# A change to a kernel

A Trainium2 kernel in Tile. Each change is traced through the code before it is run; then its result is given, and at the end why.

## The inputs

From the reference program:

~~~python
D_MODEL = 2048
BATCH = 1
SEQ = 256
DEPTH = 1
HEAD_DIM = 128
N_Q_HEADS = 8
N_KV_HEADS = 2
Q_GROUP = N_Q_HEADS // N_KV_HEADS
ATTN_W = N_Q_HEADS * HEAD_DIM
KV_W = N_KV_HEADS * HEAD_DIM
Q_BLOCK = 128
ROPE_AXIS_DIM = HEAD_DIM // 2
ROPE_THETA = 10000.0
GRID_W = 64
CONV_W = D_MODEL // 2
CONV_K = 3
OFF_Q = 0
OFF_K = OFF_Q + ATTN_W
OFF_V = OFF_K + KV_W
OFF_CH = OFF_V + KV_W
OFF_CB = OFF_CH + CONV_W
OFF_CC = OFF_CB + CONV_W
OFF_GA = OFF_CC + CONV_W
OFF_GC = OFF_GA + D_MODEL
W_IN = OFF_GC + D_MODEL
PEER_HEADS = 8
PEER_N_KEYS = 128
PEER_N_EXPERTS = PEER_N_KEYS * PEER_N_KEYS
PEER_DK = 256
PEER_HALF = PEER_DK // 2
PEER_TOPK = 16
PEER_CHUNK = 128
PLE_DIM = 256
EPS = 1e-6
N_HEADS = 16
HEAD_DIM_2 = D_MODEL // N_HEADS
N_KV_GROUPS = 4
GROUP_SIZE = N_HEADS // N_KV_GROUPS
Q_DIM = N_HEADS * HEAD_DIM_2
KV_DIM = N_KV_GROUPS * HEAD_DIM_2
CMP_LEN = 32
CMP_STRIDE = 16
SEL_BLOCK = 64
SEL_TOPN = 16
WINDOW = 512
Q_BLOCK_2 = 64
SSM_CH = D_MODEL
SSM_GROUP = 16
def setup_inputs(seed=0):
    out = dict(first_inputs(seed))
    for name, value in second_inputs(seed + 1).items():
        if name != "x":
            out[name + "_2"] = value
    return out
def setup_inputs(seed=0):
    import zlib
    import numpy as np
    out = dict(_drawn_inputs(seed))
    spreads = {}
    factors = {'g_q': 6.424,
     'g_k': 6.157,
     'g_ple': 6.447,
     'g_mix_2': 8.0,
     'pe_ck_2': 8.0,
     'pe_cv_2': 7.503,
     'a_re_2': 64.0,
     'a_im_2': 38.624,
     'log_dt_2': 49.064,
     'b_re_2': 55.752,
     'b_im_2': 53.944,
     'c_re_2': 54.504,
     'c_im_2': 56.408,
     'b_glu_2': 41.147,
     'g_mlp_2': 4.19,
     'g_final_2': 7.187}
    for name, (base, spread) in spreads.items():
        noise = np.random.default_rng([zlib.crc32(name.encode()), seed]).standard_normal(out[name].shape)
        drawn = base * np.exp(spread * noise) if base else spread * noise
        out[name] = __import__('jax').numpy.asarray(drawn.astype(out[name].dtype))
    for name, factor in factors.items():
        out[name] = (out[name] * factor).astype(out[name].dtype)
    return out
~~~

## The kernel

This version passes the check below. Parts that the changes do not touch are left out, as marked.

~~~python
import math
from collections import deque
from contextlib import ExitStack
import numpy as np
import concourse.bass as bass
import concourse.tile as tile
from concourse import mybir
F32 = mybir.dt.float32
# ... lines 9 to 14 stand in the diff
PSUM = bass.MemoryType.PSUM
DRAM = bass.MemoryType.DRAM
T = 256
D = 2048
KT = 16
EPS = 1e-6
JBS = [56, 40, 32]
NEG_BIG = -3.0e38
# ... lines 23 to 29 stand in the diff
def _blocks_f(w):
    k, m = w.shape
    return np.ascontiguousarray(w.reshape(k // 128, 128, m // 128, 128).transpose(2, 1, 0, 3)).reshape(m // 128, 128, k)
def _blocks_t(w, n=512):
    k, m = w.shape
# ... lines 35 to 37 left out
def layout(i):
# ... lines 39 to 48 left out
    ch, cb, cc = (_blocks_f(w[:, 1536 + 1024 * j:1536 + 1024 * (j + 1)]) for j in range(3))
    o["w_conv"] = np.stack([ch, cc, cb], axis=1).reshape(24, 128, 2048)
# ... lines 51 to 58 left out
    col = np.tile(np.arange(64), rows).astype(f)
    inv = (f(10000.0) ** (-np.arange(0, 64, 2, dtype=f) / f(64))).astype(f)
    ar, ac = row[:, None] * inv[None], col[:, None] * inv[None]
# ... lines 62 to 77 left out
    part = lambda c0, n: _blocks_f(w[:, c0:c0 + n])
# ... lines 79 to 110 left out
class K:
    def __init__(self, ctx, tc, I, out, dbg=None, NH=14):
        self.tc, self.nc, self.I, self.out, self.dbg = tc, tc.nc, I, out, dbg
        ep = lambda **k: ctx.enter_context(tc.tile_pool(**k))
        self.cst = ep(name="cst", bufs=1)
# ... lines 116 to 118 left out
        self.ps = ep(name="ps", bufs=1, space=PSUM)
        self.dr = ep(name="dr", bufs=1, space=DRAM)
        self.V = tc.nc.vector
        self.MM = tc.nc.tensor.matmul
        self.bg, self.lazy = deque(), deque()
        self.credit = 0.0
    def act(self, o, i, f=AF.Copy, **k):
        return self.nc.scalar.activation(o, i, f, **k)
    def h(self, shape, dt=F32, name="h"):
        return self.hp.tile(shape, dt, tag="H", name=name)
    LONG = ("rstd", "acc", "cond")
    NT = {"T0": 6, "T1": 4, "T2": 4, "A2": 2, "P2": 4, "S2": 2, "S1": 2, "pc": 2}
    OWN = {"uh": "A2", "p1": "P2", "p2": "P2", "hh": "P2", "ijT": "S2", "gT": "S1", "bp": "S2", "cp": "S1", "pc": "pc"}
    def t1(self, name, bufs=2, shape=(128, T), dt=F32):
        n = int(np.prod(shape[1:])) * 4
        if name in ("ca", "cb"):
            return self.tp.tile(list(shape), dt, tag=name, name=name, bufs=2 if name == "ca" else 3)
        if name in self.LONG:
            return self.tp.tile(list(shape), dt, tag=name, name=name, bufs=1)
        tag = self.OWN.get(name) or ("T0" if n <= 512 else "T1" if n <= 1024 else "T2")
        return self.tp.tile(list(shape), dt, tag=tag, name=name, bufs=self.NT[tag])
    def pst(self, name="ps"):
        return self.ps.tile([128, 2, T], F32, tag="ps", name=name, bufs=3)
    def pmt(self, name="pm"):
        return self.ps.tile([128, 512], F32, tag="pm", name=name, bufs=4)
    def dma(self, o, i):
        return self.nc.sync.dma_start(o, i)
    def task(self, cost, fn):
        self.bg.append((cost, fn))
    def later(self, cost, fn):
        self.lazy.append((cost, fn))
    def pop(self):
        cost, fn = (self.bg or self.lazy).popleft()
# ... lines 152 to 158 stand in the diff
        while self.bg or (both and self.lazy):
            self.pop()
        self.credit = max(self.credit, 0.0)
    def dma_w(self, o, i):
        return self.nc.sync.dma_start(o, i)
    def show(self, name, ap):
        if self.dbg and name in self.dbg:
            self.dma(self.dbg[name], ap)
    def const(self, name, shape=None, dt=F32):
        src = self.I[name]
        t = self.cst.tile(list(shape or src.shape), dt, name="c_" + name)
        self.dma(t, src)
        return t
    def x_out(self):
# ... lines 173 to 200 stand in the diff
        self.act(dst[:, 0], src)
        self.V.tensor_sub(dst[:, 1], src, dst[:, 0].bitcast(F32))
    def split_scaled(self, dst, src, scale):
        self.act(dst[:, 0], src, AF.Copy, scale=scale)
        self.V.scalar_tensor_tensor(dst[:, 1], src, scale, dst[:, 0].bitcast(F32), op0=OP.mult, op1=OP.subtract)
    def hl_alloc(self, nk, name="hl"):
        ts = []
        def get(k):
            while len(ts) <= k // 4:
                ts.append(self.h([128, 4, 2, T], F32R, name=name))
            return ts[k // 4][:, k % 4]
        return get
    def mm_f(self, ps, w, hl, nk, c0=0, k0=0, start=True, stop=True):
        for k in range(nk):
            hi, lo = w(c0 + k * 128, 128)
            x = hl(k0 + k)
            self.MM(ps, lhsT=hi, rhs=x, start=start and k == 0, stop=False, skip_group_check=True)
            self.MM(ps[:, 1], lhsT=lo, rhs=x[:, 0], start=False, stop=stop and k == nk - 1, skip_group_check=True)
    def gemm_f(self, src, hl, nk=KT):
# ... lines 220 to 225 stand in the diff
            self.act(a, ps[:, 0])
            if out is None:
# ... lines 228 to 245 stand in the diff
        for i, s in enumerate(srcs):
            self.nc.tensor.transpose(pm[:, i * 128:(i + 1) * 128], s, self.ident)
        self.act(dst, pm[:, :n * 128].rearrange("p (n t) -> p n t", n=n))
    def bcast_load(self, name, src_row, n, tile_=None):
        t = tile_ if tile_ is not None else self.cst.tile([128, n], F32, name=name)
        self.dma(t, bass.AP(tensor=src_row.tensor, offset=src_row.offset, ap=[[0, 128], [1, n]]))
        return t
    def setup(self):
        nc, V = self.nc, self.V
        self.x = [self.h([128, 8, T], F32, name="x") for _ in range(2)]
        self.xk = lambda k: self.x[k // 8][:, k % 8]
        self.ones = self.cst.tile([128, 128], F32, name="ones")
        V.memset(self.ones, 1.0)
        self.gcols = self.const("gcols")
# ... lines 260 to 280 stand in the diff
                kv = self.h([128, 2, 512], F32, "kv")
            pt = [self.pst("pt") for _ in range(2)]
            for kb in range(4):
                if c == 0:
                    xs = self.x[kb // 2][:, 4 * (kb % 2):4 * (kb % 2) + 4]
                    self.dma(xs, I["xT"][:, 4 * kb:4 * kb + 4])
                w = self.wload(I["w_qkv"][c * 4 + kb], pieces=2 if c == 0 else 1)
                for kk in range(4):
                    k = kb * 4 + kk
                    if c == 0:
# ... lines 291 to 300 stand in the diff
                act(rt, pm[:, :2])
            for tt in range(2):
                dst = kv[:, tt] if c == 2 else qz[:, tt, c * 512:(c + 1) * 512]
                act(dst, pt[tt].rearrange("p a b -> p (a b)"), AF.Copy, scale=rt[:, tt:tt + 1])
            if c == 0:
                self.dma(self.ada, I["b_ada"])
                hl = self.hl_alloc(KT, "hhl")
                for k in range(KT):
                    t = self.t1("cb", 3)
                    V.scalar_tensor_tensor(t, self.xk(k), self.g(0, k), rstd, op0=OP.mult, op1=OP.mult)
                    self.split(hl(k), t)
# ... lines 312 to 315 left out
                self.dma(rope, I["rope"])
# ... lines 317 to 325 left out
        ohl = self.hl_alloc(8, "ohl")
        rs = self.t1("rsh", 1, (128, 2, 10))
        def head_norm():
            ssq = self.t1("ssq", 1, (128, 2, 10))
            for tt in range(2):
# ... lines 331 to 337 stand in the diff
            z = src.rearrange("p (n d) -> p n d", n=n)
            V.tensor_mul(a, z, tab[:, tt, j][:, None, :].to_broadcast([128, n, 128]))
            for hf in range(2):
                for ax in range(2):
                    o = slice(ax * 64 + hf * 32, ax * 64 + hf * 32 + 32)
                    i = slice(ax * 64 + (1 - hf) * 32, ax * 64 + (1 - hf) * 32 + 32)
                    V.tensor_mul(b[:, :, o], z[:, :, i], tab[:, tt, j + 1, o][:, None, :].to_broadcast([128, n, 32]))
            V.tensor_add(a, a, b)
            V.tensor_mul(a, a, rs[:, tt, h0:h0 + n, None].to_broadcast([128, n, 128]))
# ... lines 347 to 351 left out
        def head(hd):
            g = hd // 4
            pm = self.pmt("psc").rearrange("p (a s) -> p a s", a=2)
            for qt in range(2):
                self.MM(pm[:, qt], lhsT=qT[:, hd, qt * 128:(qt + 1) * 128], rhs=kT[:, g], start=True, stop=True)
# ... lines 357 to 361 left out
            for qt in range(2):
                act(pr[:, qt], pm[:, qt], AF.Exp, bias=mx[:, qt:qt + 1], scale=sc, accum_out=sm[:, qt:qt + 1])
            V.reciprocal(sm, sm)
# ... lines 365 to 369 left out
            po = self.pmt("po")[:, :T]
            for sh in range(2):
                self.MM(po, lhsT=kv[:, sh, 256 + g * 128:256 + (g + 1) * 128], rhs=pT[:, sh], start=sh == 0, stop=sh == 1)
            self.split(ohl(hd), po)
        self.task(1.0, head_norm)
        for tt in range(2):
# ... lines 376 to 382 left out
        for m in range(8):
            a = self.comb(self.gemm_f(I["w_conv"][3 * m], hl))
            self.tick(2.0)
            b = self.comb(self.gemm_f(I["w_conv"][3 * m + 1], hl))
            self.tick(2.0)
# ... lines 388 to 392 left out
            act(c, up[:, 1:T + 1], AF.Copy, scale=convw[:, m, 1:2])
            V.scalar_tensor_tensor(c, up[:, 0:T], convw[:, m, 0:1], c, op0=OP.mult, op1=OP.add)
            V.scalar_tensor_tensor(c, up[:, 2:T + 2], convw[:, m, 2:3], c, op0=OP.mult, op1=OP.add)
            b = self.comb(self.gemm_f(I["w_conv"][3 * m + 2], hl))
            V.tensor_mul(c, c, b)
            self.split(chl(m), c)
            self.tick(1.0)
        mhl = self.hl_alloc(KT, "mhl")
        for m in range(KT):
            sg = []
            for j in range(2):
                s = self.comb(self.gemm_f(I["w_gate"][3 * m + j], hl))
                o = self.t1("sg", 3)
                act(o, s, AF.Sigmoid)
                sg.append(o)
                self.tick(1.2)
            w = self.wload(I["w_gate"][3 * m + 2])
            ys = []
            for j, src in enumerate((ohl, chl)):
                ps = self.pst()
                self.mm_f(ps, w, src, 8, c0=1024 * j)
                y = self.comb(ps)
                V.tensor_mul(sg[j], sg[j], y)
# ... lines 416 to 430 stand in the diff
        hi, lo = w(c0, n)
        for tt in range(2):
            o = pt[tt].rearrange("p a b -> p (a b)")[:, :n]
            s = slice(tt * 128, (tt + 1) * 128)
            self.MM(o, lhsT=x[:, 0, s], rhs=hi, start=start, stop=False, skip_group_check=True)
            self.MM(o, lhsT=x[:, 0, s], rhs=lo, start=False, stop=False, skip_group_check=True)
            self.MM(o, lhsT=x[:, 1, s], rhs=hi, start=False, stop=stop, skip_group_check=True)
# ... lines 438 to 445 stand in the diff
        self.dma(subk, I["subk"])
        sco = [self.h([128, 16, 128], F32, "sco") for _ in range(2)]
        pm = None
        for hp in range(16):
            o = self.comb(self.gemm_f(I["w_pq"][hp], qhl))
            q = self.t1("qp", 2)
            V.tensor_mul(q, o, rstd)
            if hp % 4 == 0:
                pm = [self.pmt("psc") for _ in range(2)]
            for tt in range(2):
                self.MM(pm[tt][:, hp % 4 * 128:(hp % 4 + 1) * 128], lhsT=q[:, tt * 128:(tt + 1) * 128], rhs=subk[:, hp], start=True, stop=True)
                if hp % 4 == 3:
                    act(sco[tt][:, hp - 3:hp + 1], pm[tt].rearrange("p (n d) -> p n d", n=4))
            t = self.t1("xg", 2)
            V.scalar_tensor_tensor(t, self.xk(hp), self.g(1, hp), rstd, op0=OP.mult, op1=OP.mult)
            self.split(uhl(hp), t)
            self.tick(1.0 if hp < 12 else 0.0)
        for tt in range(2):
# ... lines 464 to 467 left out
        for b, nb in enumerate(JBS):
            gel = []
            for j in range(nb):
                if j % 8 == 0:
                    gel.append(self.h([128, 8, T], F32, "gel"))
                o = self.comb(self.gemm_f(I["peer_u"][j0 + j], uhl))
                act(gel[j // 8][:, j % 8], o, AF.Gelu)
                self.tick(U_TICK[b > 0])
            if b == 0:
                self.flush()
                ya = [self.h([128, D], F32, "ya") for _ in range(2)]
            last = b == len(JBS) - 1
            for dh in range(2):
                pm = lambda: self.pmt("pv").rearrange("p (a b) -> p a b", a=2)
                pt = [self.pst("pv")] + [pm() if dh else self.pst("pv") for _ in range(2)] + [pm()]
                pt = [pt[:2], pt[2:]]
                for j in range(nb):
                    g = gel[j // 8][:, j % 8]
                    if dh == 0:
                        if j % 8 == 0:
                            gt = self.h([128, 16, 8, 16], F32, "gt")
                            self.dma(gt.rearrange("p c j t -> p c (j t)"),
# ... lines 490 to 493 left out
                    if j % 2 == 0:
                        w = self.wload(I["peer_v"][:, j0 + j:j0 + j + 2, dh * 1024:(dh + 1) * 1024],
                                       view=lambda d: d.rearrange("p (j c) -> p j c", j=2))
                    for tt in range(2):
                        s = slice(tt * 128, (tt + 1) * 128)
                        for part, ws in ((0, (0, 1)), (1, (0,))):
                            for wi in ws:
                                for dc in range(2):
                                    o = pt[tt][dc].rearrange("p a b -> p (a b)")
                                    self.MM(o, lhsT=hh[:, part, s], rhs=w(j % 2 * 1024 + dc * 512, 512)[wi],
                                            start=j == 0 and part == 0 and wi == 0,
                                            stop=j == nb - 1 and part == 1, skip_group_check=True)
                    self.tick(V_TICK[dh])
                    if last and dh and j == 12:
                        self.ple_load(0)
                with self.tc.high_priority(2 * PRI):
                    for tt in range(2):
                        for dc in range(2):
                            dst = ya[tt][:, dh * 1024 + dc * 512:dh * 1024 + (dc + 1) * 512]
                            src = pt[tt][dc].rearrange("p a b -> p (a b)")
                            if b == 0:
                                act(dst, src)
                            else:
# ... lines 517 to 524 stand in the diff
                    if dh:
                        self.flush()
                        self.ple_proj()
            if b == 0:
                self.queue_params()
            j0 += nb
        for i in range(2):
            self.show(f"x2_{i}", self.x[i])
    def x2_tile(self, m, ya):
        pm = self.pmt("px")
        for tt in range(2):
# ... lines 536 to 542 stand in the diff
        ij = self.t1("ijT", 1, (128, 2, T))
        ijg = [ij[:, 0], ij[:, 1], self.t1("gT")]
        self.gd = self.dr.tile([16, 128, 2048], F32, name="gd")
        B = [{}, {}]
        def alloc(tt):
# ... lines 548 to 550 left out
        def level1(tt, hp):
            sv, si = B[tt]["sv"], B[tt]["si"]
            src = sco[tt][:, hp]
            s2 = self.t1("s2", 2, (128, 128))
            V.max(sv[:, hp, 0:8], src)
            V.max_index(si[:, hp, 0:8], sv[:, hp, 0:8], src)
            V.match_replace(s2, sv[:, hp, 0:8], src, NEG_BIG)
            V.max(sv[:, hp, 8:16], s2)
            V.max_index(si[:, hp, 8:16], sv[:, hp, 8:16], s2)
        def cands(tt):
# ... lines 561 to 563 left out
            V.tensor_tensor(b["cand"], sv[:, 0::2, :, None].to_broadcast([128, 8, 16, 16]),
                            sv[:, 1::2, None, :].to_broadcast([128, 8, 16, 16]), op=OP.add)
            b["tv"] = self.t1("tv", 1, (128, 8, 16))
            b["tp"] = self.t1("tpo", 1, (128, 8, 16), U32)
        def level2(tt, hd):
            b = B[tt]
            tv, tp = b["tv"], b["tp"]
            src = b["cand"][:, hd].rearrange("p a b -> p (a b)")
            s2 = self.t1("s3", 2)
            V.max(tv[:, hd, 0:8], src)
            V.max_index(tp[:, hd, 0:8], tv[:, hd, 0:8], src)
            V.match_replace(s2, tv[:, hd, 0:8], src, NEG_BIG)
            V.max(tv[:, hd, 8:16], s2)
            V.max_index(tp[:, hd, 8:16], tv[:, hd, 8:16], s2)
        def softmax(tt):
# ... lines 579 to 581 left out
            V.tensor_tensor(tv, tv, mx[:, :, None].to_broadcast([128, 8, 16]), op=OP.subtract)
            act(tv, tv, AF.Exp)
            V.tensor_reduce(mx, tv, axis=AX.X, op=OP.add)
# ... lines 585 to 610 left out
        gs = {}
# ... lines 612 to 643 left out
    def queue_ada(self, j0, j1, fin):
        V, I, act = self.V, self.I, self.act
        box = {}
# ... lines 647 to 650 left out
        def gemv(kq, j):
# ... lines 652 to 654 left out
            for e in range(4):
                v = w[:, e * 512:(e + 1) * 512]
                V.scalar_tensor_tensor(v, v, 1.0, box["c"], op0=OP.mult, op1=OP.mult, accum_out=s[:, e:e + 1])
            V.tensor_add(self.ada[:, 4 * j:4 * j + 4], self.ada[:, 4 * j:4 * j + 4], s)
        def scale(e):
            s = self.ada[:, 48 * e + 16:48 * e + 32]
            V.scalar_tensor_tensor(self.gs[:, e], s, 1.0, self.gcols[:, 3 + e], op0=OP.add, op1=OP.mult)
        for kq in range(4):
            self.later(0.1, lambda kq=kq: start(kq))
            for j in range(j0, j1):
                self.later(2.5, lambda kq=kq, j=j: gemv(kq, j))
        if fin is not None:
            self.later(0.3, lambda: scale(fin))
    def ple_load(self, half):
        V, I, act = self.V, self.I, self.act
        if half == 0:
            pT = self.t1("pT", 2, (128, 2, T))
            self.dma(pT, I["pT"])
            self.php = [self.t1("php", 1, (128, 2, T), F32R) for _ in range(2)]
            for k in range(2):
                self.split(self.php[k], pT[:, k])
            self.plp = []
        wp = self.h([128, 8, 2, 128], F32, "wp")
        self.dma(wp.rearrange("p a b c -> p (a b c)"), I["w_ple"][half])
        self.wq = [self.h([128, 8, 2, 128], F32R, "wq") for _ in range(2)]
        act(self.wq[0], wp)
        V.tensor_sub(self.wq[1], wp, self.wq[0].bitcast(F32))
    def ple_proj(self):
        self.plp.append(self.h([128, 8, T], F32, "plp"))
        for m in range(0, 8, 2):
            pm = self.pst("pp")
            for e in range(2):
                for k in range(2):
                    wh, wl = (w[:, m + e, k] for w in self.wq)
                    x = self.php[k]
                    for n, (w, xx) in enumerate(((wl, x[:, 0]), (wh, x[:, 1]), (wh, x[:, 0]))):
                        self.MM(pm[:, e], lhsT=w, rhs=xx, start=k == 0 and n == 0, stop=k == 1 and n == 2, skip_group_check=True)
            self.act(self.plp[-1][:, m:m + 2], pm)
# ... lines 693 to 713 stand in the diff
    def queue_params(self):
        nc, V, I, act = self.nc, self.V, self.I, self.act
        self.s5m = self.cst.tile([128, 64], F32, name="s5m")
        self.s5k = self.cst.tile([128, 2, 64], F32, name="s5k")
        self.ed = self.dr.tile([KT, 128, 4, 512], F32, name="ed")
        box = {}
        def start():
            t = self.h([128, 2, 16, 64], F32, "pw")
            box["pw"] = t[:, 0].rearrange("p (c l) n -> p c l n", c=2)
            self.scr = lambda n: t[:, 1, 8 * (n[0] == "g") + int(n[1])]
        def params():
            prm = self.t1("prm", 1, (128, 3, 64))
            self.dma(prm, I["s5p"])
            pw = box["pw"]
# ... lines 728 to 742 left out
            V.reciprocal(den, den)
            V.tensor_scalar(lr, lr, -1.0, None, op0=OP.add)
# ... lines 745 to 747 left out
            V.tensor_mul(self.s5k[:, 0], a, den)
# ... lines 749 to 751 left out
            V.tensor_mul(self.s5k[:, 1], a, den)
        def powers():
            pw = box["pw"]
# ... lines 755 to 762 left out
        def table(p0):
            S = {}
            def low():
# ... lines 766 to 770 left out
                for l in range(6):
                    n = 1 << l
                    for c in range(2):
                        V.tensor_tensor(uv[:, c, :, :, :n], e[:, :, :, :n],
                                        box["pw"][:, c, l, p0:p0 + 2, None, None].to_broadcast([128, 2, 2, n]), op=OP.mult)
                    V.tensor_sub(e[:, :, 0, n:2 * n], uv[:, 0, :, 0, :n], uv[:, 1, :, 1, :n])
                    V.tensor_add(e[:, :, 1, n:2 * n], uv[:, 0, :, 1, :n], uv[:, 1, :, 0, :n])
            def scale(l):
                n = 1 << l
                for q in range(2):
                    act(S["uv"][:, 0, q, :, :n], S["e"][:, q, :, :n], AF.Copy, scale=box["pw"][:, 1, l, p0 + q:p0 + q + 1])
            def add(l):
                n = 1 << l
                e, uv = S["e"], S["uv"]
                for q in range(2):
                    pr = box["pw"][:, 0, l, p0 + q:p0 + q + 1]
                    for c, op in ((0, OP.subtract), (1, OP.add)):
                        V.scalar_tensor_tensor(e[:, q, c, n:2 * n], e[:, q, c, :n], pr, uv[:, 0, q, 1 - c, :n], op0=OP.mult, op1=op)
                if l == 7:
                    self.dma(self.ed[p0 // 4, :, p0 % 4:p0 % 4 + 2], S["t"][:, 0].rearrange("p (q x) -> p q x", q=2))
            return low, scale, add
        self.later(0.1, start)
        self.later(8.0, params)
# ... lines 794 to 809 stand in the diff
        for p0 in range(0, 66, 2):
            if prev:
                self.later(0.6, lambda t=prev: (t[2](6), t[1](7)))
            cur = table(p0) if p0 < 64 else None
            if cur:
                self.later(1.9, lambda t=cur: (t[0](), t[1](6)))
            if prev:
                self.later(0.9, lambda t=prev: t[2](7))
            prev = cur
    def s5_exp(self, out, x):
        V = self.V
# ... lines 821 to 824 left out
        V.tensor_scalar(n, c, 1.4426950408889634, magic, op0=OP.mult, op1=OP.add)
        V.tensor_scalar(n, n, magic, None, op0=OP.subtract)
        V.scalar_tensor_tensor(r, n, -0.693359375, c, op0=OP.mult, op1=OP.add)
        V.scalar_tensor_tensor(r, n, 2.12194440054690583e-4, r, op0=OP.mult, op1=OP.add)
        co = [1.0 / math.factorial(k) for k in range(9)]
        V.tensor_scalar(p, r, co[8], co[7], op0=OP.mult, op1=OP.add)
        for k in range(6, -1, -1):
            V.tensor_mul(p, p, r)
            V.tensor_scalar(p, p, co[k], None, op0=OP.add)
        V.tensor_scalar(n1, n, 0.5, magic, op0=OP.mult, op1=OP.add)
        V.tensor_scalar(n1, n1, magic, None, op0=OP.subtract)
        V.tensor_sub(n, n, n1)
        for e in (n1, n):
            i = t("e5").bitcast(mybir.dt.int32)
            V.tensor_scalar(e, e, 127.0, 8388608.0, op0=OP.add, op1=OP.mult)
# ... lines 840 to 842 left out
    def s5_sincos(self, so, co, th):
        V = self.V
# ... lines 845 to 847 left out
        V.tensor_scalar(k, th, 2.0 / math.pi, magic, op0=OP.mult, op1=OP.add)
        V.tensor_scalar(k, k, magic, None, op0=OP.subtract)
        rest, first = math.pi / 2, True
        for bits in (8, 8, 8, 8, 24):
# ... lines 852 to 854 left out
            V.scalar_tensor_tensor(r, k, -piece, th if first else r, op0=OP.mult, op1=OP.add)
            first = False
        V.tensor_mul(z, r, r)
        V.tensor_scalar(s, z, 2.7557319e-6, -1.9841270e-4, op0=OP.mult, op1=OP.add)
        for cf in (8.3333333e-3, -1.6666667e-1):
            V.tensor_mul(s, s, z)
            V.tensor_scalar(s, s, cf, None, op0=OP.add)
# ... lines 862 to 864 left out
        V.tensor_scalar(c, z, -2.7557319e-7, 2.4801587e-5, op0=OP.mult, op1=OP.add)
        for cf in (-1.3888889e-3, 4.1666667e-2, -0.5):
            V.tensor_mul(c, c, z)
            V.tensor_scalar(c, c, cf, None, op0=OP.add)
        V.tensor_mul(c, c, z)
        V.tensor_scalar(c, c, 1.0, None, op0=OP.add)
        V.tensor_scalar(q, k, 0.25, -0.375, op0=OP.mult, op1=OP.add)
        V.tensor_scalar(q, q, magic, None, op0=OP.add)
        V.tensor_scalar(q, q, magic, None, op0=OP.subtract)
        V.scalar_tensor_tensor(q, q, -4.0, k, op0=OP.mult, op1=OP.add)
        V.tensor_scalar(od, q, 1.0, None, op0=OP.is_equal)
        V.tensor_scalar(w, q, 3.0, None, op0=OP.is_equal)
        V.tensor_add(od, od, w)
        ev = k
        V.tensor_scalar(ev, od, -1.0, 1.0, op0=OP.mult, op1=OP.add)
# ... lines 880 to 886 left out
        V.tensor_scalar(w, w, 1.0, None, op0=OP.add)
        V.tensor_mul(so, r, w)
        V.tensor_scalar(w, q, 1.0, None, op0=OP.is_equal)
        V.tensor_scalar(z, q, 2.0, None, op0=OP.is_equal)
        V.tensor_add(w, w, z)
        V.tensor_scalar(w, w, -2.0, 1.0, op0=OP.mult, op1=OP.add)
# ... lines 893 to 906 stand in the diff
    def s5_stages(self, kt, u, ys):
        nc, V, I, act = self.nc, self.V, self.I, self.act
        uh = self.t1("uh", 2, (128, 2, T), F32R)
        self.split(uh, u)
        act(ys(kt), u, AF.Copy, scale=self.g(7, kt))
        et = self.h([128, 4, 2, T], F32, "et2")
        self.dma(et.rearrange("p q c t -> p q (c t)"), self.ed[kt])
        b = self.t1("b", 2, (128, 2, 128))
        self.dma(b, I["s5b"][kt])
        m = self.t1("bp", 2, (128, 2, 2, 128), F32R)
        bp = [m[:, j] for j in range(2)]
        cp = self.t1("cp", 2, (128, 4, 2, 32))
        self.dma(cp.rearrange("p q r n -> p (q r n)"), self.cd[kt])
# ... lines 920 to 922 left out
        def inputs(q):
            rows = slice(32 * q, 32 * q + 32)
            pb = S[q] = self.pmt("pb").rearrange("p (c t) -> p c t", c=2)
            for r in range(2):
                for n, (i, j) in enumerate(((0, 0), (0, 1), (1, 0))):
                    self.MM(pb[:, r], lhsT=bp[i][rows, r], rhs=uh[rows, j], start=n == 0, stop=n == 2)
        def scan(q):
            pb, e, g = S[q], et[:, q], 4 * kt + q
            er, ei = (e[:, j:j + 1, :].to_broadcast([128, 2, T]) for j in range(2))
# ... lines 932 to 937 left out
            for r in range(2):
                V.tensor_tensor_scan(p1[:, r], self.s5m[:, g:g + 1].to_broadcast([128, T]), p1[:, r], 0.0, op0=OP.mult, op1=OP.add)
# ... lines 940 to 944 left out
        def outputs(q):
            if q == 0:
                S["py"] = self.ps.tile([128, T], F32, tag="py", name="py", bufs=1)
# ... lines 948 to 951 left out
                V.tensor_add(y, y, S["py"])
                act(y, y, AF.Gelu_apprx_tanh)
        return inputs, scan, outputs
    def compress(self, kcv):
        nc, V, I, act = self.nc, self.V, self.I, self.act
# ... lines 957 to 959 left out
        def stage(e, lh):
# ... lines 961 to 970 left out
            for l in range(16):
                o = 16 * lh
                bl = self.t1("bl", 4, (128, 4, 15))
                src = kcv[:, 4 * e:4 * e + 4, o + l:o + l + 225:16]
# ... lines 975 to 991 left out
        V, act = self.V, self.act
# ... lines 993 to 995 left out
        pm = self.pmt("psc")
# ... lines 997 to 1006 left out
        V.tensor_reduce(mx, v, axis=AX.X, op=OP.max)
        V.tensor_tensor(v, v, bc(mx), op=OP.subtract)
        act(v, v, AF.Exp)
        V.tensor_tensor(v, v, self.cmask[:, 1, :, None, :].to_broadcast([128, 2, 4, 15]), op=OP.mult)
        V.tensor_reduce(mx, v, axis=AX.X, op=OP.add)
# ... lines 1012 to 1014 left out
        V.tensor_tensor(v, v, bc(mx), op=OP.mult)
        return pc
    def nsa_stages(self, qh, ksw, vsw, vc, pc, gn):
        nc, V, act = self.nc, self.V, self.act
# ... lines 1019 to 1021 left out
        def scores(hd, br):
            q, kt = qh(hd), ksw[:, 4 * br + hd // 4]
# ... lines 1024 to 1064 left out
    def block2_mix(self):
        nc, V, I, act = self.nc, self.V, self.I, self.act
        hl = self.norm_mod(0, "u1")
# ... lines 1068 to 1071 left out
        ys = lambda m: yt[m // 8][:, m % 8]
        kcv = self.h([128, 8, T], F32, "kcv")
# ... lines 1074 to 1094 left out
        def gates():
            ps = self.pst()
# ... lines 1097 to 1116 left out
        def gb(m):
            def go():
                if m % 8 == 0:
                    sgb.append(self.h([128, 8, T], F32, "sgb"))
                o = self.comb(self.gemm_f(I["w2_gb"][m], hl))
                act(sgb[m // 8][:, m % 8], o, AF.Sigmoid)
            return go
        work = [fm(I["w2_kcv"], m, kcv[:, m]) for m in range(8)]
# ... lines 1125 to 1134 left out
        for i, w in enumerate(work):
            if n < KT and len(blocks) >= U_STEP * n:
                blocks.append(("u", n))
                n += 1
            pos.append(len(blocks))
            blocks.append(("w", w))
        at = [[] for _ in range(len(blocks) + 1)]
        def put(t, fn):
            at[min(int(t), len(blocks))].append((t, fn))
        box = {}
        kc, vc, cst = self.compress(kcv)
        for j, fn in enumerate(cst):
# ... lines 1147 to 1151 left out
        for j, (h, br) in enumerate(steps):
# ... lines 1153 to 1156 left out
            put(t + 1, lambda h=h, br=br: pr(h, br))
            put(t + 2, lambda h=h, br=br: va(h, br))
            t += NSA_STEP
        st5 = {}
        for p in range(64):
# ... lines 1162 to 1176 stand in the diff
        yhl = self.hl_alloc(KT, "yhl")
        for k in range(KT):
            self.split(yhl(k), ys(k))
        mhl = self.hl_alloc(KT, "m2")
        for m in range(KT):
            y = ys(m)
            V.tensor_mul(y, y, sgb[m // 8][:, m % 8])
            o = self.comb(self.gemm_f(I["w_glu"][m], yhl))
            act(o, o, AF.Sigmoid, bias=self.g(6, m))
# ... lines 1186 to 1216 stand in the diff
                for e in range(2):
                    self.mm_f(ps, self.wload(I["w_down"][m, 2 * half + e]), rl, KT, k0=16 * e, start=e == 0, stop=e == 1)
# ... lines 1219 to 1232 stand in the diff
        self.peer()
        self.ple()
        self.block2_mix()
        self.mlp()
def build(tc, I, out, dbg=None):
    with ExitStack() as ctx:
        K(ctx, tc, I, out, dbg).run()
def kernel(**inputs):
# ... lines 1241 to 1244 left out
    aps = {n: nc.dram_tensor("in_" + n, v.shape, mybir.dt.from_np(v.dtype), kind="ExternalInput").ap()
# ... lines 1246 to 1251 left out
    return np.ascontiguousarray(y.transpose(2, 1, 0)).reshape(1, T, D)
~~~

## The check

Each version is built for the chip and then run in the instruction-level simulator with its race detector on. The run must end, and the outputs must be finite and agree with the reference within bounds. A version can fail by a data race, a semaphore race, a deadlock, NaN or inf, wrong values, a read of memory that it has not written, or a refusal by the build. The simulator fills memory that was never written with NaN and refuses most reads of bytes that still belong to an earlier tile. Tile gives a tile its slot at its first write; tiles of one tag take their slots in the order in which the code first writes them, while other ready work may be reordered; a deadlock over slots is found when the kernel is built. The race detector takes semaphore waits and drains, with what follows from them, as order. Queue order serves between TensorE's matmuls and transposes, except in the row-tile case below; on another engine it does not order a compute instruction's write after an earlier compute instruction's read, whatever the distance. It also counts as data races, when nothing orders them, two engines on one PSUM bank and 32-partition quadrant, reads included; two matmuls from different row tiles of one tiling mode into one bank and quadrant; and two Pool instructions in which different Q7 cores both read or both write the same 16 partitions, the cores being counted from each operand's start partition. A wait on an engine's compute instruction covers its earlier compute instructions. Most reads of SBUF or PSUM bytes last written under another tensor's name are refused, padding included.

## Change 1, to the kernel above

~~~diff
--- before.py
+++ after.py
@@ -9,6 +9,7 @@
 F32R = mybir.dt.float32r
 BF16 = mybir.dt.bfloat16
 U32 = mybir.dt.uint32
+I32 = mybir.dt.int32
 AF = mybir.ActivationFunctionType
 OP = mybir.AluOpType
 AX = mybir.AxisListType
@@ -23,7 +24,8 @@
 PRI = 5000
 U_STEP = 5.1
 NSA_STEP = 1.4
-GLU_TICK = 1.6
+GLU_TICK = 1.4
+MLP_TICK = 1.5
 LAZY_TICK = 1.7
 U_TICK = (3.3, 1.2)
 V_TICK = (0.4, 0.6)
@@ -152,7 +154,10 @@
         self.credit -= cost
         fn()
     def tick(self, us):
-        self.credit = min(self.credit + (us if self.bg else min(us, LAZY_TICK)), 8.0)
+        if self.bg:
+            self.credit = min(self.credit + us, 8.0)
+        elif self.lazy:
+            self.credit = min(self.credit + min(us, LAZY_TICK), max(2.6, self.lazy[0][0]))
         while (self.bg or self.lazy) and self.credit >= 0.5 * (self.bg or self.lazy)[0][0]:
             self.pop()
     def flush(self, both=False):
@@ -173,28 +178,32 @@
         self.xd = self.dr.tile([128, KT, T], F32, name="xd")
         for i in range(2):
             self.dma(self.xd[:, 8 * i:8 * i + 8], self.x[i])
-    def x_in(self):
-        self.x = [self.h([128, 8, T], F32, name="x") for _ in range(2)]
-        for i in range(2):
-            self.dma(self.x[i], self.xd[:, 8 * i:8 * i + 8])
-    def wload(self, src, cols=2048, view=None, pieces=1):
+    def x_in(self, i):
+        self.x = (self.x if i else []) + [self.h([128, 8, T], F32, name="x")]
+        self.dma(self.x[i], self.xd[:, 8 * i:8 * i + 8])
+    def wload(self, src, cols=2048, view=None, pieces=1, later=False):
         w = self.st.tile([128, 2048], F32, tag="w", name="w", bufs=3)
         dst = w[:, :cols]
         for i in range(pieces):
             n = cols // pieces
             self.dma_w(view(dst) if view else dst[:, i * n:(i + 1) * n], src if pieces == 1 else src[:, i * n:(i + 1) * n])
-        parts = []
-        for c in range(0, cols, 1024):
+        parts = {}
+        def part(e):
+            c = 1024 * e
             n = min(1024, cols - c)
             wh = self.st.tile([128, 1024], F32R, tag="wh", name="wh", bufs=3)
             wl = self.st.tile([128, 1024], F32R, tag="wl", name="wl", bufs=3)
             with self.tc.high_priority(PRI):
                 self.act(wh[:, :n], w[:, c:c + n])
                 self.V.tensor_sub(wl[:, :n], w[:, c:c + n], wh[:, :n].bitcast(F32))
-            parts.append((wh, wl))
+            parts[e] = wh, wl
+        for e in range(0 if later else -(-cols // 1024)):
+            part(e)
         def get(c0, n):
-            h, l = parts[c0 // 1024]
-            c = c0 % 1024
+            e, c = c0 // 1024, c0 % 1024
+            if e not in parts:
+                part(e)
+            h, l = parts[e]
             return h[:, c:c + n], l[:, c:c + n]
         return get
     def split(self, dst, src):
@@ -220,6 +229,13 @@
         ps = self.pst()
         self.mm_f(ps, self.wload(src), hl, nk)
         return ps
+    def gemm_group(self, srcs, hl):
+        pss = [self.pst() for _ in srcs]
+        ws = [self.wload(src, later=True) for src in srcs]
+        for e in range(2):
+            for ps, w in zip(pss, ws):
+                self.mm_f(ps, w, hl, 8, c0=1024 * e, k0=8 * e, start=e == 0, stop=e == 1)
+        return pss
     def comb(self, ps, out=None):
         with self.tc.high_priority(2 * PRI):
             a = self.t1("ca")
@@ -228,18 +244,6 @@
                 out = self.t1("cb", 3)
             self.V.tensor_add(out, ps[:, 1], a)
         return out
-    def rsqrt(self, out, src, scale, shape):
-        ms = self.t1("rq0", 1, shape)
-        r = self.t1("rq1", 1, shape)
-        t = self.t1("rq2", 1, shape)
-        V = self.V
-        V.tensor_scalar(ms, src, scale, EPS, op0=OP.mult, op1=OP.add)
-        self.act(t, ms, AF.Sqrt)
-        V.reciprocal(r, t)
-        V.tensor_mul(t, r, r)
-        V.tensor_mul(t, t, ms)
-        V.tensor_scalar(t, t, -0.5, 1.5, op0=OP.mult, op1=OP.add)
-        V.tensor_mul(out, r, t)
     def transpose4(self, dst, srcs):
         pm = self.pmt("pt")
         n = len(srcs)
@@ -260,21 +264,52 @@
         self.g = lambda n, k: self.gcols[:, n, k:k + 1]
         self.ada = self.cst.tile([128, 96], F32, name="ada")
         self.gs = self.cst.tile([128, 2, KT], F32, name="gs2")
-    def sumsq(self, acc, k, first):
-        sq = acc if first else self.t1("sq", 2)
+    def sumsq(self, k):
+        if k == 0:
+            self.acc = [self.t1("acc")]
+        sq = self.acc[0] if k == 0 else self.t1("sq", 2)
         self.act(sq, self.xk(k), AF.Square)
-        if not first:
-            self.V.tensor_add(acc, acc, sq)
-    def rstd_from(self, acc, out):
-        pm = self.pmt("pss")
-        self.MM(pm[:, :T], lhsT=self.ones, rhs=acc, start=True, stop=True)
-        self.rsqrt(out, pm[:, :T], 1.0 / D, (128, T))
+        if k == KT - 1:
+            self.acc.append(sq)
+        elif k:
+            self.V.tensor_add(self.acc[0], self.acc[0], sq)
+    def inv_sqrt(self, ms, out):
+        V = self.V
+        shape = list(ms.shape)
+        r, h, t = (self.t1(n, 1, shape) for n in ("rq1", "rq2", "rq3"))
+        V.tensor_scalar(r.bitcast(I32), ms.bitcast(I32), -0.5, 1597463007.0, op0=OP.mult, op1=OP.add)
+        V.tensor_mul(h, ms, r)
+        V.tensor_mul(h, h, r)
+        V.tensor_scalar(t, h, 0.375, -1.25, op0=OP.mult, op1=OP.add)
+        V.tensor_mul(t, t, h)
+        V.scalar_tensor_tensor(r, t, 1.875, r, op0=OP.add, op1=OP.mult)
+        V.tensor_mul(h, ms, r)
+        V.tensor_mul(h, h, r)
+        V.scalar_tensor_tensor(out, h, -3.0, r, op0=OP.add, op1=OP.mult)
+    def rstd_row(self):
+        V = self.V
+        with self.tc.high_priority(2 * PRI):
+            pm = self.pmt("pss")
+            for n, a in enumerate(self.acc):
+                for tt in range(2):
+                    self.MM(pm[:, 2 * n + tt:2 * n + tt + 1], lhsT=a[:, tt * 128:(tt + 1) * 128], rhs=self.ones[:, :1], start=True, stop=True)
+            ms, col = self.t1("rq0", 1, (128, 2)), self.t1("rt", 1, (128, 2))
+            V.tensor_scalar(ms, pm[:, :2], 1.0 / D, EPS, op0=OP.mult, op1=OP.add)
+            V.scalar_tensor_tensor(ms, pm[:, 2:4], 1.0 / D, ms, op0=OP.mult, op1=OP.add)
+            self.inv_sqrt(ms, col)
+            pm = self.pmt("pss")[:, :T]
+            for tt in range(2):
+                self.MM(pm[:, tt * 128:(tt + 1) * 128], lhsT=col[:, tt:tt + 1].to_broadcast([128, 128]), rhs=self.ident, start=True, stop=True)
+            rstd = self.t1("rstd", 1)
+            self.act(rstd, pm, AF.Copy, scale=-0.5)
+        return rstd
+    def scaled(self, m, g):
+        if m == 0:
+            self.xg = [self.h([128, 8, T], F32, "xg") for _ in range(2)]
+        self.act(self.xg[m // 8][:, m % 8], self.xk(m), AF.Copy, scale=g)
     def mixer(self):
         nc, V, I, act = self.nc, self.V, self.I, self.act
         xhl = self.hl_alloc(KT, "xhl")
-        acc = self.t1("acc", 1)
-        rstd = self.t1("rstd", 1)
-        rt = self.cst.tile([128, 2], F32, name="rt")
         qz = self.h([128, 2, 1024], F32, "qz")
         for c in range(3):
             if c == 2:
@@ -291,10 +326,11 @@
                         self.split_scaled(xhl(k), self.xk(k), self.g(0, k))
                     self.mm_t(pt, w, kk * 512, 512, xhl(k), k == 0, k == KT - 1)
                     if c == 0:
-                        self.sumsq(acc, k, k == 0)
+                        self.sumsq(k)
             if c == 0:
                 self.ident = self.const("ident")
-                self.rstd_from(acc, rstd)
+                rstd = self.rstd_row()
+                rt = self.cst.tile([128, 2], F32, name="rt")
                 pm = self.pmt("prt")
                 for tt in range(2):
                     self.MM(pm[:, tt:tt + 1], lhsT=rstd[0:1, tt * 128:(tt + 1) * 128], rhs=self.ones[0:1, 0:1], start=True, stop=True)
@@ -331,7 +367,9 @@
                 for hd in range(10):
                     src = qz[:, tt, hd * 128:(hd + 1) * 128] if hd < 8 else kv[:, tt, (hd - 8) * 128:(hd - 7) * 128]
                     act(self.t1("junk", 2, (128, 128)), src, AF.Square, accum_out=ssq[:, tt, hd:hd + 1])
-            self.rsqrt(rs, ssq, 1.0 / 128, (128, 2, 10))
+            V.tensor_scalar(ssq, ssq, 1.0 / 128, EPS, op0=OP.mult, op1=OP.add)
+            self.inv_sqrt(ssq, rs)
+            V.tensor_scalar(rs, rs, -0.5, None, op0=OP.mult)
         def rotate(tt, src, n, j, h0):
             ab = self.h([128, 2, n, 128], F32, "rab")
             a, b = ab[:, 0], ab[:, 1]
@@ -416,15 +454,13 @@
             V.tensor_add(sg[0], sg[0], sg[1])
             self.split(mhl(m), sg[0])
             self.tick(0.8)
-        acc = self.t1("acc", 1)
         qhl = self.qhl = self.hl_alloc(KT, "qhl")
         for m in range(KT):
             o = self.comb(self.gemm_f(I["w_out1"][m], mhl))
             V.tensor_add(self.xk(m), self.xk(m), o)
-            self.sumsq(acc, m, m == 0)
+            self.sumsq(m)
             self.split_scaled(qhl(m), self.xk(m), self.g(1, m))
             self.tick(1.2 if m < 12 else 0.0)
-        self.acc = acc
         for i in range(2):
             self.show(f"x1_{i}", self.x[i])
     def mm_t(self, pt, w, c0, n, x, start, stop):
@@ -438,8 +474,7 @@
     def peer(self):
         nc, V, I, act = self.nc, self.V, self.I, self.act
         qhl = self.qhl
-        rstd = self.t1("rstd", 1)
-        self.rstd_from(self.acc, rstd)
+        rstd = self.rstd_row()
         uhl = self.hl_alloc(KT, "uhl")
         self.x_out()
         subk = self.h([128, 16, 128], F32, "subk")
@@ -517,8 +552,8 @@
                                 V.tensor_add(dst, dst, src)
                 if last:
                     if dh == 0:
-                        self.x_in()
-                        self.acc = self.t1("acc", 1)
+                        self.x_in(0)
+                        self.x_in(1)
                         self.xhl = self.hl_alloc(KT, "xhl")
                     for m in range(8 * dh, 8 * dh + 8):
                         self.task(1.5, lambda m=m: self.x2_tile(m, ya))
@@ -536,7 +571,7 @@
             self.nc.tensor.transpose(pm[:, tt * 128:(tt + 1) * 128], ya[tt][:, m * 128:(m + 1) * 128], self.ident)
         self.V.tensor_add(self.xk(m), self.xk(m), pm[:, :T])
         self.split_scaled(self.xhl(m), self.xk(m), self.g(2, m))
-        self.sumsq(self.acc, m, m == 0)
+        self.sumsq(m)
     def queue_choice(self, sco):
         nc, V, I, act = self.nc, self.V, self.I, self.act
         iota = self.const("iota")
@@ -693,21 +728,20 @@
     def ple(self):
         nc, V, I, act = self.nc, self.V, self.I, self.act
         xhl = self.xhl
-        rstd = self.t1("rstd", 1)
-        self.rstd_from(self.acc, rstd)
-        acc = self.t1("acc", 1)
+        first = self.gemm_group([I["w_pg"][m] for m in range(2)], xhl)
+        rstd = self.rstd_row()
+        self.ple_load(1)
         for m in range(KT):
-            if m == 1:
-                self.ple_load(1)
+            if m == 5:
                 self.ple_proj()
-            o = self.comb(self.gemm_f(I["w_pg"][m], xhl))
+            o = self.comb(first[m] if m < 2 else self.gemm_f(I["w_pg"][m], xhl))
             V.tensor_mul(o, o, rstd)
             act(o, o, AF.Sigmoid)
             V.tensor_mul(o, o, self.plp[m // 8][:, m % 8])
             V.tensor_add(self.xk(m), self.xk(m), o)
-            self.sumsq(acc, m, m == 0)
+            self.sumsq(m)
+            self.scaled(m, self.gs[:, 0, m:m + 1])
             self.tick(1.0)
-        self.acc = acc
         self.flush(True)
         for i in range(2):
             self.show(f"x3_{i}", self.x[i])
@@ -794,16 +828,19 @@
         self.later(4.0, powers)
         self.cd = self.dr.tile([KT, 128, 256], F32, name="cd")
         def outputs(kt):
-            c = self.t1("c", 2, (128, 4, 2, 32))
-            self.dma(c, I["s5c"][kt])
-            cp = self.t1("cpw", 2, (128, 4, 2, 32))
-            ct = self.t1("ct", 2, (128, 4, 2, 32))
-            kk = [self.s5k[:, j, 4 * kt:4 * kt + 4, None, None].to_broadcast([128, 4, 2, 32]) for j in range(2)]
-            V.tensor_tensor(cp, c, kk[0], op=OP.mult)
-            V.tensor_tensor(ct, c, kk[1], op=OP.mult)
-            V.tensor_sub(cp[:, :, 0], cp[:, :, 0], ct[:, :, 1])
-            V.scalar_tensor_tensor(cp[:, :, 1], cp[:, :, 1], -1.0, ct[:, :, 0], op0=OP.mult, op1=OP.subtract)
-            self.dma(self.cd[kt], cp.rearrange("p q r n -> p (q r n)"))
+            c = box["c"]
+            if kt < KT - 1:
+                load(kt + 1)
+            t = self.t1("cpw", 2, (128, 2, 4, 2, 32))
+            for j in range(2):
+                V.tensor_tensor(t[:, j], c, self.s5k[:, j, 4 * kt:4 * kt + 4, None, None].to_broadcast([128, 4, 2, 32]), op=OP.mult)
+            V.tensor_sub(t[:, 0, :, 0], t[:, 0, :, 0], t[:, 1, :, 1])
+            V.scalar_tensor_tensor(t[:, 0, :, 1], t[:, 0, :, 1], -1.0, t[:, 1, :, 0], op0=OP.mult, op1=OP.subtract)
+            self.dma(self.cd[kt], t[:, 0].rearrange("p q r n -> p (q r n)"))
+        def load(kt):
+            box["c"] = self.t1("c", 2, (128, 4, 2, 32))
+            self.dma(box["c"], I["s5c"][kt])
+        self.later(0.0, lambda: load(0))
         for kt in range(KT):
             self.later(1.2, lambda kt=kt: outputs(kt))
         prev = None
@@ -893,14 +930,16 @@
         V.tensor_mul(co, s, w)
     def norm_mod(self, e, name):
         V = self.V
-        rstd = self.t1("rstd", 1)
-        self.rstd_from(self.acc, rstd)
+        rstd = self.rstd_row()
         hl = self.hl_alloc(KT, name)
         for k in range(KT):
-            t = self.t1("cb", 3)
-            V.scalar_tensor_tensor(t, self.xk(k), self.gs[:, e, k:k + 1], rstd, op0=OP.mult, op1=OP.mult)
+            xg = self.xg[k // 8]
+            n = {0: 2, 2: 2}.get(k, 4 if k % 4 == 0 else 0)
+            if n:
+                xn = xg[:, k % 8:k % 8 + n]
+                V.tensor_tensor(xn, xn, rstd[:, None, :].to_broadcast([128, n, T]), op=OP.mult)
+            t, x = xg[:, k % 8], hl(k)
             sh = self.ada[:, 48 * e + k:48 * e + k + 1]
-            x = hl(k)
             self.act(x[:, 0], t, AF.Identity, bias=sh)
             V.scalar_tensor_tensor(x[:, 1], t, sh, x[:, 0].bitcast(F32), op0=OP.add, op1=OP.subtract)
         return hl
@@ -1162,15 +1201,19 @@
             t = 1 + U_STEP * p / 4
             for e in range(3):
                 put(t + e, lambda p=p, e=e: st5[p // 4][e](p % 4))
+        first = self.gemm_group([I["w2_u"][0], I["w2_kcv"][0]], hl)
         for i, (kind, w) in enumerate(blocks):
             if kind == "u":
-                st5[w] = self.s5_stages(w, self.comb(self.gemm_f(I["w2_u"][w], hl)), ys)
+                st5[w] = self.s5_stages(w, self.comb(self.gemm_f(I["w2_u"][w], hl) if w else first[0]), ys)
+            elif i < 2:
+                self.comb(first[i], kcv[:, i - 1])
             else:
                 w()
             for _, fn in sorted(at[i], key=lambda a: a[0]):
                 fn()
         for _, fn in sorted(at[-1], key=lambda a: a[0]):
             fn()
+        self.credit = 0.0
         self.queue_ada(16, 20, 1)
         for i in range(2):
             self.show(f"ya_{i}", qs[i])
@@ -1186,31 +1229,34 @@
             V.tensor_mul(o, o, y)
             V.tensor_add(o, o, qh(m))
             self.split(mhl(m), o)
+            if m in (7, 11):
+                self.x_in(m // 4 - 1)
             self.tick(GLU_TICK)
-        self.x_in()
-        acc = self.t1("acc", 1)
         for m in range(KT):
             o = self.comb(self.gemm_f(I["w_out2"][m], mhl))
             V.scalar_tensor_tensor(self.xk(m), o, self.ada[:, 32 + m:33 + m], self.xk(m), op0=OP.mult, op1=OP.add)
-            self.sumsq(acc, m, m == 0)
-            self.tick(GLU_TICK if m < 12 else 0.0)
-        self.flush(True)
+            self.sumsq(m)
+            if m < 12:
+                self.tick(GLU_TICK)
+            if m == 11:
+                self.flush(True)
+            for k in [*range(4 * (m - 12), 4 * (m - 11)), m] if 12 <= m < 15 else [m] if m == 15 else []:
+                self.scaled(k, self.gs[:, 1, k:k + 1])
         self.queue_ada(20, 24, None)
-        self.acc = acc
         for i in range(2):
             self.show(f"h1_{i}", self.x[i])
     def mlp(self):
         nc, V, I, act = self.nc, self.V, self.I, self.act
         hl = self.norm_mod(1, "u2")
-        acc = self.t1("acc", 1)
+        first = self.gemm_group([I["w_up"][m] for m in range(2)], hl)
         for half in range(2):
             rl = self.hl_alloc(32, "rl")
             for m in range(32):
-                o = self.comb(self.gemm_f(I["w_up"][32 * half + m], hl))
+                o = self.comb(first[m] if half == 0 and m < 2 else self.gemm_f(I["w_up"][32 * half + m], hl))
                 act(o, o, AF.Relu)
                 act(o, o, AF.Square)
                 self.split(rl(m), o)
-                self.tick(1.4)
+                self.tick(MLP_TICK if half or m > 2 else 0.0)
             self.flush(True)
             for m in range(KT):
                 ps = self.pst()
@@ -1219,14 +1265,13 @@
                 o = self.comb(ps)
                 V.scalar_tensor_tensor(self.xk(m), o, self.ada[:, 80 + m:81 + m], self.xk(m), op0=OP.mult, op1=OP.add)
                 if half:
-                    self.sumsq(acc, m, m == 0)
-        rstd = self.t1("rstd", 1)
-        self.rstd_from(acc, rstd)
-        for k in range(0, KT, 4):
-            o = self.h([128, 4, T], F32, "o")
-            for e in range(4):
-                V.scalar_tensor_tensor(o[:, e], self.xk(k + e), self.g(5, k + e), rstd, op0=OP.mult, op1=OP.mult)
-            self.dma(self.out[:, k:k + 4], o)
+                    self.sumsq(m)
+                    act(self.xk(m), self.xk(m), AF.Copy, scale=self.g(5, m))
+        rstd = self.rstd_row()
+        for k, n in ((0, 2), (2, 2), (4, 4), (8, 4), (12, 4)):
+            x = self.x[k // 8][:, k % 8:k % 8 + n]
+            V.tensor_tensor(x, x, rstd[:, None, :].to_broadcast([128, n, T]), op=OP.mult)
+            self.dma(self.out[:, k:k + n], x)
     def run(self):
         self.setup()
         self.mixer()
~~~

### Trace

1. Hunks in order.
- I32, GLU_TICK 1.4 and MLP_TICK are set. `tick` caps lazy credit at `max(2.6, cost)`.
- `x_in(i)` loads one half of x.
- `wload` makes `wh`/`wl` on demand.
- `gemm_group` holds two "ps" tiles.
- `rsqrt` and `rstd_from` go. `sumsq(k)` keeps `[acc, sq15]`; `inv_sqrt` (T0 tiles rq1..3), `rstd_row` (rq0, rt, two "pm" tiles) and `scaled` (two H tiles `xg`) come in.
- mixer, head_norm, peer and x2_tile use them.
- ple gets `first`, an early `ple_load(1)` and `scaled`.
- queue_params prefetches `c` (T1); `cpw` becomes 2048 B (T2).
- norm_mod multiplies `xg` in place. block2_mix and mlp get groups, moved x_in and flush, and in-place output.

2. `tick`: with bg or lazy empty, is `[0]` of an empty deque reached? `elif self.lazy` and the while's `(self.bg or self.lazy) and` guard both. Credit is unchanged when nothing waits. The cap never falls below the head's cost, so a pop at half cost stays reachable.

3. `wload`. Eager: cols=2048 gives `-(-2048//1024)` = 2 parts, the same as before. With `later`, `get(0,128)` makes part 0 and `get(1024,128)` makes part 1. In `gemm_group` the parts arise as w0/0, w1/0, w0/1, w1/1. "wh" has 3 slots, and w0/0 has finished its eight k before w1/0's matmuls, so the fourth part waits only on earlier matmuls. "w" uses 2 of 3. Accumulation: start at e=0,k=0 on `ps` (512 columns, one bank), stop at e=1,k=7; the two groups sit in separate tiles, hence separate banks, so neither start clears the other's bits.

4. `sumsq`: k=0 writes acc, k=1..14 add, and k=15 appends its square. `acc` (1 slot) is rewritten only after an earlier rstd_row has read it, in mixer, peer, ple, block2 and mlp alike. Does sq15 in T1 (4 slots) starve others? It is held until the next rstd_row. Together with one `c` that leaves two slots for rotating `sq`, whose readers are already emitted. In peer, rstd_row comes before queue_choice's tiles. No cycle appears on the printed lines.

5. `rstd_row`. Four matmuls write columns 0..3 of one bank, each start and stop. The Trainium skill's PSUM page says a first matmul clears bits, not data, so the earlier columns survive. out[token] = Σ_p a[p,token]·1, the sum over partitions; columns 0,1 come from acc and 2,3 from sq15. The first VectorE read takes `pm[:, :2]`; the second takes `pm[:, 2:4]` with ms in SBUF, so each has one PSUM tensor input. ms = (S0+S1)/2048 + EPS. Broadcast: lhsT is col repeated over 128 columns and rhs is ident, so out[m,n] = col[n]. The stationary step of 0 stays on the free axis and is an ordinary element step. `self.ident` is loaded one line before the first call. T0 holds rq0, rt, rq1, rq2, rq3: five of six.

6. `inv_sqrt` arithmetic. VectorE converts int32 to fp32, so `-0.5*i + 1597463007` rounds at about 2^30, ulp 64 or 128. Relative to a mantissa of 2^23 that is about 1e-5, far below the seed's 3.4 %. Then h = ms·r², and r·(1.875 − 1.25h + 0.375h²) is the cubic step: error about 2.5·0.034³ ≈ 1e-4. The last step gives (h−3)·r = −2/√ms with error about 1.5e-8. The factor −0.5 is applied by `scale=-0.5` in rstd_row and by `tensor_scalar(rs, rs, -0.5...)` in head_norm. Signs and scale agree.

7. head_norm's T0: `junk` is 512 B and rotates with no later reader. ssq, rq1, rq2, rq3 and rs make five. That fits six.

8. ple reads `self.gs[:, 0, m]` at m=0, where formerly the read followed `flush(True)`. Is `scale(0)` emitted by then? The call that queues ada's first part is left out; the printed later calls are (16,20,1) and (20,24,None), so the earlier columns are j 0..15. If queued ahead of queue_params, they cost at most 4·(0.1+16·2.5)+0.3 = 160.7. After block 0's flush bg is empty until the last block's dh=0 ends. Ticks there: block 0 V 56·1.0 = 56; block 1 40·(1.2+1.0) = 88; block 2 32·1.2+32·0.4 = 51. That is 195, before counting mixer ticks, and each is below 1.7 and below the cap. The budget covers scale(0).

9. H slots in ple (14). x 2, xhl 4, plp 1, wq 2, pw 1, two tables 2, xg[0] 1 = 13. `ple_proj` at m=5 adds plp[1]: 14. `wp`'s readers are already emitted. After that wq frees, and xg[1] at m=8 gives 2+4+2+2+1+2 = 13. It fits exactly, taking the left-out table tile `t` as one 8 KiB H tile, as its DMA of [128,2,512] suggests. `plp[1]` is first read at m=8, after m=5.

10. queue_params: `load(0)` precedes `outputs(0)` in the FIFO. outputs(kt) takes box["c"], then loads kt+1; kt=15 loads nothing. t[:,0]=c·k0, t[:,1]=c·k1; the subtraction and the negated form match the old ones. T2 has two php tiles held, leaving two slots for `cpw`.

11. norm_mod: n is 2, 2, 4, 4, 4 at k=0, 2, 4, 8, 12, each row multiplied once before its act. All of `xg` is written: ple covers 0..15. block2 at m=12 writes 0-3 and 12, m=13 4-7 and 13, m=14 8-11 and 14, m=15 15. `flush(True)` at m=11 runs scale(1) before `gs[:,1]` is read.

12. block2 blocks: u0 is appended first, then work[0]; the next u needs len ≥ 5.1. So blocks[1] is the kcv 0 work and `kcv[:, 0]` is its target, provided left-out lines do not reorder work. x_in(0) at m=7 and x_in(1) at m=11 both come before out2 reads xk. At m=7: yhl 4, mhl 2, yt 2, sgb 2, qs 2, x 1 = 13.

13. mlp: rl 8, hl 4 and x 2 are 14, with xg's reads already emitted. The output is x·g5, squared-summed before scaling, then ·rstd; slices (0,2),(2,2),(4,4),(8,4),(12,4) cover 16. gate columns 80+ come from (20,24), flushed before w_down.

14. Weighing: no fault follows from the printed lines. The riskiest new access is ple's early read of `gs[:, 0]`, closed by the 195-against-160.7 tick budget, with the exact 14-slot fill in ple second; both lean on left-out lines for the queue's position and tile sizes. A pass is forecast.

Verdict before the run: it passes the check (chance of passing: 80 in 100).

### Result

The version passed the check.

## Why change 1 passed

A near version read memory that it had not written, or went out of bounds:

~~~text
RuntimeError: Attempt to read data for sbuf tensor gs2_79 (id: 11) accessed memory that's uninitialized
~~~

From that version to this one:

~~~diff
--- before.py
+++ after.py
@@ -305,6 +305,6 @@
         return rstd
     def scaled(self, m, g):
-        if m % 8 == 0:
-            self.xg = (self.xg if m else []) + [self.h([128, 8, T], F32, "xg")]
+        if m == 0:
+            self.xg = [self.h([128, 8, T], F32, "xg") for _ in range(2)]
         self.act(self.xg[m // 8][:, m % 8], self.xk(m), AF.Copy, scale=g)
     def mixer(self):
@@ -1237,7 +1237,10 @@
             V.scalar_tensor_tensor(self.xk(m), o, self.ada[:, 32 + m:33 + m], self.xk(m), op0=OP.mult, op1=OP.add)
             self.sumsq(m)
-            self.scaled(m, self.gs[:, 1, m:m + 1])
-            self.tick(GLU_TICK if m < 12 else 0.0)
-        self.flush(True)
+            if m < 12:
+                self.tick(GLU_TICK)
+            if m == 11:
+                self.flush(True)
+            for k in [*range(4 * (m - 12), 4 * (m - 11)), m] if 12 <= m < 15 else [m] if m == 15 else []:
+                self.scaled(k, self.gs[:, 1, k:k + 1])
         self.queue_ada(20, 24, None)
         for i in range(2):
~~~

The place most easily broken is `self.scaled(k, self.gs[:, 1, k:k + 1])` in block2_mix. `gs[:, 1]` is written only by `scale(1)`, the last lazy task of `queue_ada(16, 20, 1)`. Four rounds of 0.1 + 4·2.5, or 40.4 of cost, stand before it.

Credit starts at `self.credit = 0.0`. The sixteen GLU ticks give 16·1.4 = 22.4, and twelve more in the out2 loop bring 39.2, still short of 40.4. Only `if m == 11:` with `self.flush(True)` therefore guarantees that `scale(1)` is emitted. The reads begin at m=12, with k=0..3 and 12.

The near version called `self.scaled(m, ...)` from m=0 and flushed after the loop. Its message, uninitialized `gs2_79`, fits that read. The message names only the tile, but the `gs[:, 0]` reads are the same in both versions and pass here, which leaves `gs[:, 1]`.

Because k=12 now precedes k=8, `scaled` must also take both `xg` tiles at m=0. Under the old `m % 8` form `xg[1]` would not yet exist at k=12 (not run).

The deciding rule comes from the message and the check: memory must be written before it is read. In the code, a queued task writes only once it is popped.

On a chip. No chip run of this version is shown, and a pass in the simulator leaves that open.

The trace in hindsight. Step 11 decided it: `flush(True)` at m=11 "runs scale(1) before `gs[:,1]` is read". That flush, with the reads moved to m=12, is what separates this version from the near one. The recounts hold: 160.7 against 56 + 88 + 51.2 = 195.2 in step 8, 13 and 14 H slots in steps 9 and 13, and the k order in step 11.

Step 14 ranked ple's `gs[:, 0]` as riskiest, while the near failure lay in the block2 read. Steps 8, 9 and 12 rest partly on left-out lines: the ada queue's position, the table tile's size, and the order of `work`. The pass settles those doubts for the build and the simulator only.

To carry over. When a read is moved ahead of a flush of deferred tasks, sum the queue's cost before the task that writes those bytes and the credit given by the first read. If the credit falls short, that task must be made to pop before the read, for example by a flush, as here.
